# A change to a kernel

A Trainium2 kernel in raw Bass. Each change is traced through the code before it is run; then its result is given, and at the end why.

## The inputs

From the reference program:

~~~python
D_MODEL = 1024
BATCH = 1
SEQ = 256
DEPTH = 2
D_MIX = D_MODEL
HEAD_DIM = 64
A_HEADS = 6
A_DIM = A_HEADS * HEAD_DIM
IDX_HEADS = 4
IDX_DIM = 64
TOPK_MAX = 256
Q_BLOCK = 128
B_HEADS = 6
B_DK = 64
B_DV = 64
B_DIM = B_HEADS * B_DV
HGRN_CHUNK = 64
C_GROUPS = 4
C_DIM = D_MIX - A_DIM - B_DIM
C_GROUP_DIM = C_DIM // C_GROUPS
C_CHUNK = 128
ROPE_THETA = 10000.0
F_DENSE = 2816
N_EXPERTS = 8
TOP_K = 2
F_EXPERT = 3584
N_DENSE = (DEPTH + 1) // 2
N_MOE = DEPTH // 2
EPS = 1e-6
IN_WIDTHS = (A_DIM, HEAD_DIM, HEAD_DIM, IDX_HEADS * IDX_DIM, IDX_DIM, IDX_HEADS, B_HEADS * B_DK, B_HEADS * B_DK, B_HEADS * B_DV, B_HEADS * B_DV, 2 * C_DIM)
IN_DIM = sum(IN_WIDTHS)
N_HEADS = 16
HEAD_DIM_2 = D_MODEL // N_HEADS
HD = N_HEADS * HEAD_DIM_2
ROT_DIM = HEAD_DIM_2 // 4
ROPE_THETA_2 = 500000.0
N_KV_GROUPS = 2
HEADS_PER_GROUP = N_HEADS // N_KV_GROUPS
CMP_LEN = 32
CMP_STRIDE = 16
CMP_HIDDEN = 256
SLC_LEN = 64
SLC_TOPK = 16
WIN = 512
D_FF = 2816
CONV_W = 3
RMS_EPS = 1e-6
def setup_inputs(seed=0):
    out = dict(first_inputs(seed))
    for name, value in second_inputs(seed + 1).items():
        if name != "x":
            out[name + "_2"] = value
    return out
def setup_inputs(seed=0):
    import zlib
    import numpy as np
    out = dict(_drawn_inputs(seed))
    spreads = {}
    factors = {'hgrn_out_norm': 5.776,
     'gmlp_vnorm_g': 6.969,
     'gmlp_vnorm_b': 5.397,
     'gmlp_b_s': 8.0,
     'a_norm_2': 4.771,
     'a_b_f_2': 2.905,
     'a_q_gain_2': 8.0,
     'a_k_gain_2': 7.431,
     'kv_norm_2': 8.0,
     'kc_pe_2': 8.0,
     'vc_pe_2': 62.87,
     'kc_gain_2': 22.422,
     'ks_gain_2': 8.0,
     'kw_gain_2': 8.0,
     'b_norm_2': 8.0,
     'b_b_gate_2': 47.689,
     'b_q_gain_2': 8.0,
     'f_norm_2': 2.732,
     'f_conv_b_2': 5.722}
    for name, (base, spread) in spreads.items():
        noise = np.random.default_rng([zlib.crc32(name.encode()), seed]).standard_normal(out[name].shape)
        drawn = base * np.exp(spread * noise) if base else spread * noise
        out[name] = __import__('jax').numpy.asarray(drawn.astype(out[name].dtype))
    for name, factor in factors.items():
        out[name] = (out[name] * factor).astype(out[name].dtype)
    return out
~~~

## The kernel

This version passes the check below. Parts that the changes do not touch are left out, as marked.

~~~python
from contextlib import ExitStack, contextmanager
import numpy as np
import concourse.bass as bass
from concourse import mybir
F32 = mybir.dt.float32
F32R = mybir.dt.float32r
I32 = mybir.dt.int32
U32 = mybir.dt.uint32
ALU = mybir.AluOpType
ACT = mybir.ActivationFunctionType
AX = mybir.AxisListType
P = 128
D = 1024
KC = D // P
T = 256
TB = T // P
HD = 64
EPS = 1e-6
NEG = -1e30
GONE = -3e38
# ... lines 21 to 25 left out
IN_DIM = 2884
F_DENSE = 2816
N_EXPERTS, F_EXPERT = 8, 3584
HEADS2 = 16
FA_DIM = 3 * D + HEADS2
N_CMP = 15
KV_DIM = 768
NSA_DIM = D + 3 * HEADS2
MOE_SLOTS = 6 * N_EXPERTS * F_EXPERT // 512
FG = 512
NT = FG // P
# ... lines 37 to 42 left out
C_ID = 0
# ... lines 44 to 84 left out
        self.parts, self.nth, self.first, self.last, self._at = [], [], [], [], []
        n = 0
        for kind, nh, W, turn in parts:
# ... lines 88 to 112 left out
    def got(self, sem, k=1):
        self.waited[sem] = self.waited.get(sem, 0) + k
        return self._value(self.waited[sem], sem)
    def sent(self, sem, k=1):
        self.signalled[sem] = self.signalled.get(sem, 0) + k
        return self._value(self.signalled[sem], sem)
    @contextmanager
    def loop(self, n, rates):
        before = (dict(self.waited), dict(self.signalled))
# ... lines 122 to 130 left out
def build(nc, a, consts, out):
    with ExitStack() as ctx:
        def semaphore(name):
            return ctx.enter_context(nc.semaphore(name))
# ... lines 135 to 157 left out
        gain_free = semaphore("gain_free")
# ... lines 159 to 163 left out
        cmp_free = semaphore("cmp_free")
        w_used = semaphore("w_used")
# ... lines 166 to 171 left out
        x_ready = semaphore("x_ready")
# ... lines 173 to 177 left out
        heads_tr = semaphore("heads_tr")
# ... lines 179 to 207 left out
        conv_tr = semaphore("conv_tr")
        conv_sb = semaphore("conv_sb")
        raw_tr = semaphore("raw_tr")
# ... lines 211 to 217 stand in the diff
        bgate_added = semaphore("bgate_added")
        gates_sig = semaphore("gates_sig")
        lin_evac = semaphore("lin_evac")
        rows_ready = semaphore("rows_ready")
# ... lines 222 to 230 left out
        heads_ready = semaphore("heads_ready")
# ... lines 232 to 244 left out
        dup_ready = semaphore("dup_ready")
        blk_lo = semaphore("blk_lo")
        cmp_out = semaphore("cmp_out")
        kc_normed = semaphore("kc_normed")
        dve_step = semaphore("dve_step")
# ... lines 250 to 253 left out
        ld_cmp = semaphore("ld_cmp")
        ld_gain = semaphore("ld_gain")
# ... lines 256 to 260 left out
        def sb(name, shape, dt=F32):
# ... lines 262 to 266 left out
        xT_hi = sb("xT_hi", [P, KC, T], F32R)
        xT_lo = sb("xT_lo", [P, KC, T], F32R)
        aT_hi = sb("aT_hi", [P, NT, T], F32R)
        aT_lo = sb("aT_lo", [P, NT, T], F32R)
        X = sb("X", [P, TB, D])
        Zf = sb("Z", [P, TB * FA_DIM])
        mix = sb("mix", [P, TB, D])
# ... lines 274 to 277 left out
        ps = ctx.enter_context(nc.psum_tensor("ps", [P, 8, 512], F32))
        ident = const[:, C_ID:C_ID + P]
        ones = const[:, C_M01 + P:C_M01 + 2 * P]
        def zrows(width):
            return Zf[:, 0:TB * width].rearrange("p (b n) -> p b n", b=TB)
        acc = Zf[:, 0:2048].rearrange("p (b n) -> p b n", b=TB)
        H = Zf[:, 2048:4096].rearrange("p (b n) -> p b n", b=TB)
# ... lines 285 to 298 left out
        rstd = sm(2)
        stat_a = sm(32)
        stat_b = sm(32)
        rowmax, negmax, rowsum, rinv = (sm(16, i=4) for _ in range(4))
        cos1, sin1 = sm(64, b=2), sm(64, b=2)
        cos2, sin2 = sm(16, b=2), sm(16, b=2)
        cosc, sinc = sm(8), sm(8)
# ... lines 306 to 327 left out
        ar = Cut(arena)
        mod = ar(3 * D, m=3)
        a1 = ar.at
        attP = ar(1024)
# ... lines 332 to 337 left out
        attP_b = ar(1024)
        idx_rel = ar(1024)
# ... lines 340 to 342 left out
        ar.at = a1
        h_QK = ar(1536)
        h_W = ar(1536, i=2)
        ar.at = a1 + 6144
# ... lines 347 to 357 left out
        ar.at = a1 + 3072
# ... lines 359 to 362 left out
        ar.at = 0
        kvT = ar(4 * T, n=4)
        kv_v = ar(512, b=2)
        kcT = ar(32, g=2)
        vcr = ar(128, rows=N_CMP, g=2)
        b2 = ar.at
        attP2 = ar(1024)
        attT2 = ar(1024)
        qa, ka = ar(TB * HEADS2 * 66, b=2), ar(TB * HEADS2 * 66, b=2)
        attP2b, attT2b = ar(1024), ar(1024)
# ... lines 373 to 380 stand in the diff
        convT = ar(44 * 4)
        conv_rows = ar(512, j=4)
# ... lines 383 to 408 stand in the diff
        both = [("heads", 4, 66, None)] * 2
        four = [("full", 4, (b + 1) * P, "only") for b in range(TB)]
        fa = Attention(both + both + four + both + four + both + four + four, count)
# ... lines 412 to 414 left out
        def twice(x, shape):
            return x.unsqueeze(2).to_broadcast(shape)
# ... lines 417 to 425 left out
        ar.at = a1
# ... lines 427 to 443 left out
        ksg, kwg, kcg = lp[:, 144:208], lp[:, 208:272], lp[:, 272:336]
        bgate = lp[:, 336:384]
        nqg = lp[:, 384:448]
        plan = []
        def rows(w, c0, nk, f0, nf):
# ... lines 449 to 457 left out
        def linears():
# ... lines 459 to 467 left out
            for n in "kv":
                w = a[f"{n}c_w1_2"]
                s[f"{n}c"] = [(8, 256, rows(w, 0, 8, 0, 256)), (8, 256, rows(w, 8, 8, 0, 256))]
            s["nsa_in"] = linear_slots(a["b_w_in_2"][0], NSA_DIM)
            s["nsa_out"] = linear_slots(a["b_w_out_2"][0], D)
            return s
# ... lines 474 to 480 stand in the diff
        def first_slot(i):
            return max(0, 6 * i - 2)
        def gate_slot(g):
            return max(0, 3 * g - 1)
        LEN, BASE = [], {}
# ... lines 486 to 495 left out
        def _(sp):
# ... lines 497 to 499 left out
            def load(src, nk, nf):
                nonlocal n
                r = n % RAW
                if n >= RAW:
                    sp.wait_ge(w_used, n - RAW + 1)
                dst = raw[:, r, 0:nk * nf].rearrange("p (k f) -> p k f", k=nk)
                sp.dma_start(dst, src).then_inc(raw_full[r], 16)
                n += 1
# ... lines 508 to 556 left out
        def _(pool):
            counts = Counts(pool)
            got, sent = counts.got, counts.sent
            def load(dst, src, sem, **how):
                pool.dma_start(dst, src, **how).then_inc(sem, 16)
# ... lines 562 to 567 left out
            def gain_row(src):
                pool.wait_ge(gain_free, got(gain_free))
                load(gain, src.partition_broadcast(P), ld_gain)
# ... lines 571 to 606 left out
            gain_row(a["a_norm_2"][0])
            def conv_params(l):
                pool.wait_ge(conv_free, got(conv_free))
                load(conv_rows[0:44, 0:3, :], a["f_conv_w_2"][l].rearrange("j (t p) -> t j p", p=P), ld_conv)
                load(conv_rows[0:44, 3, :], a["f_conv_b_2"][l].rearrange("(t p) -> t p", p=P), ld_conv)
# ... lines 612 to 623 stand in the diff
            counts = Counts(act)
            got, sent = counts.got, counts.sent
            n, stop = [0], [ROUTED]
            def split():
# ... lines 628 to 630 left out
                if k >= HI:
                    act.wait_ge(w_used, k - HI + 1)
                act.activation(w_hi[:, k % HI, 0:LEN[k]], raw[:, r, 0:LEN[k]], ACT.Copy).then_inc(w_hi_ready, 1)
                n[0] += 1
            def upto(k):
                while n[0] <= min(k, stop[0] - 1):
                    split()
            def linear(name):
                upto(BASE[name] + len(SL[name]) - 1 + HI - 1)
            def experts(to, base):
                def silu(i, k):
                    act.wait_ge(w_used, k + 1)
# ... lines 643 to 645 left out
                def act_high():
                    act.wait_ge(to.act_tr, got(to.act_tr))
                    act.activation(aT_hi[:, :, 0:P], ps[:, 2, :].rearrange("p (j t) -> p j t", j=NT),
                                   ACT.Copy).then_inc(to.act_hi, 1)
                def gathered_high(e):
                    x0 = e % 2 * P
                    act.wait_ge(to.gathered, got(to.gathered))
                    for k in range(2):
                        act.activation(xT_hi[:, 4 * k:4 * k + 4, x0:x0 + P],
                                       ps[:, 6 + k, :].rearrange("p (c t) -> p c t", c=4),
                                       ACT.Copy).then_inc(to.xg_hi_ready, 1)
                def back_columns():
                    act.wait_ge(to.back_tr, got(to.back_tr))
                    act.activation(backT, ps[:, 3, 0:T], ACT.Copy).then_inc(to.back_sb, 1)
                def expert_rows(k):
                    act.wait_ge(w_used, k + 1)
                    act.activation(e_out.rearrange("p (k n) -> p k n", k=2), ps[:, 4:6, :],
                                   ACT.Copy).then_inc(to.out_sb, 1)
# ... lines 664 to 679 left out
                upto(base + first_slot(len(GROUPS) - 1) + 5 + HI - 1)
                act_high()
# ... lines 682 to 693 stand in the diff
                    act.activation(H[:, b, :], src[:, b, :], ACT.Square, accum_out=sumsq[:, b:b + 1]).then_inc(sumsq_ready, 1)
            def root(x, times=1):
                for _ in range(times):
                    act.wait_ge(root_in, got(root_in))
                    act.activation(x, x, ACT.Sqrt).then_inc(root_out, 1)
            def norm():
                act.wait_ge(x_ready, got(x_ready))
                square_sums(X)
                root(rstd)
                to_columns()
            def attend(at, bufs, Ts, places_of, heads=()):
                heads = iter(heads)
                def exps(i):
                    _, nh, W = at.parts[i]
# ... lines 708 to 714 left out
                def copies(i):
                    kind, nh, W = at.parts[i]
# ... lines 717 to 730 left out
                def out_high(i):
                    act.wait_ge(att_out, at.scored(i))
                    o = at.outs(i) - 1
                    hi, _ = places_of(i)
# ... lines 735 to 744 left out
            def copy_heads(dst, banks, rows_):
                act.wait_ge(heads_tr, got(heads_tr))
                for k, (bank, w) in enumerate(banks):
                    act.activation(dst[0:rows_, 512 * k:512 * k + w], ps[0:rows_, bank, 0:w], ACT.Copy).then_inc(heads_sb, 1)
# ... lines 749 to 843 left out
            act.wait_ge(x_ready, got(x_ready))
# ... lines 845 to 849 left out
            for s in (sinc, cosc):
                act.activation(s[0:N_CMP, :], s[0:N_CMP, :], ACT.Sin).then_inc(sines, 1)
# ... lines 852 to 854 left out
            act.activation(stat_b, stat_b, ACT.Exp, scale=-1.0).then_inc(lf_exp, 1)
            act.wait_ge(lf_exp, sent(lf_exp))
            act.wait_ge(lf_one, got(lf_one))
            act.activation(stat_b, stat_b, ACT.Ln).then_inc(lf_ln, 1)
# ... lines 859 to 862 left out
            def conv_layer(name):
                act.wait_ge(conv_tr, got(conv_tr))
                act.activation(convT, ps[:, 7, 0:176], ACT.Copy).then_inc(conv_sb, 1)
                norm()
                dense(name, True)
# ... lines 868 to 899 stand in the diff
        @block.tensor
        def _(pe):
# ... lines 902 to 908 left out
                return [w[:, k % of, 0:LEN[k]].rearrange("p (k f) -> p k f", k=nk)
                        for w, of in ((w_hi, HI), (w_lo, RAW))]
            def three(out_, lh, ll, rh, rl, start, stop):
# ... lines 912 to 918 stand in the diff
                while i < len(slots):
                    nk, nf, _ = slots[i]
                    per = KC // nk
                    if gi >= 2:
                        pe.wait_ge(lin_evac, got(lin_evac))
                    for part in range(per):
                        hi, lo = slot(nk)
                        for k in range(nk):
                            c = part * nk + k
                            for b in range(blocks):
                                if cond:
                                    xh, xl = (x[:, c // 2, c % 2 * P:c % 2 * P + P] for x in (xT_hi, xT_lo))
                                else:
                                    xh, xl = (x[:, c, b * P:(b + 1) * P] for x in (xT_hi, xT_lo))
# ... lines 933 to 947 stand in the diff
            def attend(at, bufs, Ts, ops):
                def transposed(i):
                    kind, nh, W = at.parts[i]
# ... lines 951 to 970 left out
                def scores(i):
                    q, k, _, heads = ops[i]
                    _, nh, W = at.parts[i]
# ... lines 974 to 982 left out
                def sums(i):
                    v = ops[i][2]
                    _, nh, W = at.parts[i]
# ... lines 986 to 1012 left out
            def dense():
                def hidden(g, m):
                    hi, lo = slot(KC)
# ... lines 1016 to 1119 left out
            for l in range(2):
# ... lines 1121 to 1132 left out
                for b in range(TB):
                    W = (b + 1) * P
# ... lines 1135 to 1161 left out
                def products(level):
                    W = h_W[:, level % 2, :]
# ... lines 1164 to 1251 left out
            pe.wait_ge(heads_ready, got(heads_ready))
# ... lines 1253 to 1264 left out
            def conv_layer(l):
                pe.wait_ge(ld_conv, 32 * (l + 1))
                for j in range(4):
                    last = pe.transpose(ps[:, 7, j * 44:(j + 1) * 44], conv_rows[0:44, j, :], ident[0:44, 0:44])
                last.then_inc(conv_tr, 1)
                pe.wait_ge(conv_sb, got(conv_sb))
                to_columns(H)
                dense()
# ... lines 1273 to 1325 stand in the diff
            def nsa_blocks(hb, copied):
                g = hb // 2
                qT = nqT[hb % 2]
# ... lines 1329 to 1342 left out
        def _(dve):
# ... lines 1344 to 1347 left out
            def split():
                k = n[0]
                dve.wait_ge(w_hi_ready, got(w_hi_ready))
                dve.tensor_tensor(w_lo[:, k % RAW, 0:LEN[k]], raw[:, k % RAW, 0:LEN[k]],
                                  w_hi[:, k % HI, 0:LEN[k]].bitcast(F32), ALU.subtract).then_inc(w_lo_ready, 1)
                n[0] += 1
            def upto(k):
                while n[0] <= min(k, stop[0] - 1):
                    split()
            def step(ins):
                ins.then_inc(dve_step, 1)
                dve.wait_ge(dve_step, sent(dve_step))
            def tt(o, x, y, op):
                step(dve.tensor_tensor(o, x, y, op))
            def ts(o, x, s1, op0, s2=None, op1=None):
                if op1 is None:
                    step(dve.tensor_scalar(o, x, s1, None, op0))
                else:
# ... lines 1366 to 1372 stand in the diff
                    nk, nf, _ = slots[i]
                    per = KC // nk
# ... lines 1375 to 1394 stand in the diff
                dve.wait_ge(sumsq_ready, got(sumsq_ready, 2))
                gains[0] += 16
                dve.wait_ge(ld_gain, gains[0])
                inv_root(rstd, sumsq, D)
                scale = gain
                if adaptive:
                    stt(mod[:, 1, :], mod[:, 1, :], 1.0, gain, ALU.add, ALU.mult)
                    scale = mod[:, 1, :]
                for b in range(TB):
                    stt(H[:, b, :], X[:, b, :], rstd[:, b:b + 1], scale, ALU.mult, ALU.mult)
                    if adaptive:
                        tt(H[:, b, :], H[:, b, :], mod[:, 0, :], ALU.add)
# ... lines 1407 to 1414 stand in the diff
                    dve.wait_ge(lin_evac, sent(lin_evac))
                return evac
            def into_residual(gate):
                def evac(gi, bank, f, nf):
# ... lines 1419 to 1424 left out
                    beat().then_inc(lin_evac, 1)
                    dve.wait_ge(lin_evac, sent(lin_evac))
                return evac
            mods = [0]
            def ada(name):
# ... lines 1430 to 1432 left out
                cb = condT.unsqueeze(2).to_broadcast([P, KC, P])
                dve.tensor_tensor(xT_lo[:, 0:4, :].rearrange("p a (b m) -> p (a b) m", b=2), cb, xT_hi[:, 0:4, :].rearrange("p a (b m) -> p (a b) m", b=2).bitcast(F32), ALU.subtract).then_inc(cond_cols, 1)
# ... lines 1435 to 1438 left out
                def evac(gi, bank, f, nf):
                    dve.tensor_tensor(flat[:, f:f + nf], flat[:, f:f + nf], ps[:, bank, 0:nf], ALU.add).then_inc(lin_evac, 1)
                    dve.wait_ge(lin_evac, sent(lin_evac))
                linear(name, evac)
            def beat():
                return dve.tensor_copy(tick[:, 1:2], tick[:, 0:1])
# ... lines 1445 to 1457 left out
            def rope(x, nh, half, cos, sin, tmp, rows_=P):
                x1, x2 = x[:, :, 0:half], x[:, :, half:2 * half]
                cb = cos.unsqueeze(1).to_broadcast([rows_, nh, half])
                sb_ = sin.unsqueeze(1).to_broadcast([rows_, nh, half])
                t = [m[:, 0:nh * half].rearrange("p (h d) -> p h d", h=nh) for m in tmp]
                for o, x_, y in ((t[0], x1, cb), (t[1], x2, sb_), (t[2], x2, cb), (t[3], x1, sb_)):
                    dve.tensor_tensor(o, x_, y, ALU.mult).then_inc(dve_step, 1)
                dve.wait_ge(dve_step, sent(dve_step, 4))
                tt(x1, t[0], t[1], ALU.subtract)
                tt(x2, t[2], t[3], ALU.add)
            def attend(at, bufs, places_of, ops):
                def maxima(i):
                    _, nh, W = at.parts[i]
# ... lines 1471 to 1475 left out
                    for h in range(nh):
                        dve.tensor_tensor_reduce(
                            out=bufs[s % 3][:, h * 256:h * 256 + W],
                            in0=ps[:, 4 * (1 - s % 2) + h % 2, (h // 2) * 256:(h // 2) * 256 + W], in1=mask,
                            scale=HD ** -0.5, scalar=GONE, op0=ALU.add, op1=ALU.max,
# ... lines 1481 to 1625 left out
            def head_norm(dst, src, nh, g, rows_=P, sq=None):
                x = src
                t = sq[0:rows_, 0:nh * HD].rearrange("p (h d) -> p h d", h=nh)
                tt(t, x, x, ALU.mult)
                step(dve.tensor_reduce(stat_a[0:rows_, 0:nh], t, AX.X, ALU.add))
                inv_root(stat_a[0:rows_, 0:nh], stat_a[0:rows_, 0:nh], HD)
                tt(dst, x, stat_a[0:rows_, 0:nh].unsqueeze(2).to_broadcast([rows_, nh, HD]), ALU.mult)
                tt(dst, dst, g[0:rows_, :].unsqueeze(1).to_broadcast([rows_, nh, HD]), ALU.mult)
# ... lines 1634 to 1647 left out
            for l in range(2):
                ada(f"ada{l}0")
                beat().then_inc(x_ready, 1)
# ... lines 1651 to 1657 stand in the diff
                             cos1[:, b, :], sin1[:, b, :], rope_t)
                for i, col in enumerate((AK, IK)):
                    step(dve.tensor_copy(k_twice[:, i], twice(z[:, :, col:col + HD], [P, TB, 2, HD])))
                dve.tensor_scalar(iw_half, z[:, :, IW:IW + IDX_HEADS], IDX_HEADS ** -0.5, None, ALU.mult).then_inc(heads_ready, 1)
                dve.wait_ge(heads_ready, sent(heads_ready))
                for b in range(TB):
                    W = (b + 1) * P
# ... lines 1665 to 1854 left out
                beat().then_inc(gain_free, 1)
                dve.wait_ge(gain_free, sent(gain_free))
            beat().then_inc(x_ready, 1)
            dve.wait_ge(x_ready, sent(x_ready))
            dve.wait_ge(sumsq_ready, got(sumsq_ready, 2))
            gains[0] += 16
            dve.wait_ge(ld_gain, gains[0])
# ... lines 1862 to 1864 left out
            beat().then_inc(gain_free, 1)
            dve.wait_ge(gain_free, sent(gain_free))
# ... lines 1867 to 1871 left out
            for b in range(TB):
                angles(posf[:, b:b + 1], inv2, 8, sin2[:, b, :], cos2[:, b, :])
            angles(posf[0:N_CMP, 2:3], inv2[0:N_CMP, :], 8, sinc[0:N_CMP, :], cosc[0:N_CMP, :])
            beat().then_inc(angles_ready, 1)
            dve.wait_ge(angles_ready, sent(angles_ready))
            beat().then_inc(x_ready, 1)
# ... lines 1878 to 1884 stand in the diff
            log_sigmoid(fa_logf, fa_logf, lf_t)
            beat().then_inc(fa_logf_ready, 1)
            dve.wait_ge(fa_logf_ready, sent(fa_logf_ready))
            for src0, dst, g in ((0, qa, qg), (D, ka, kg)):
# ... lines 1889 to 1903 left out
            beat().then_inc(heads_ready, 1)
            dve.wait_ge(heads_ready, sent(heads_ready))
# ... lines 1906 to 1911 left out
            beat().then_inc(gain_free, 1)
            dve.wait_ge(gain_free, sent(gain_free))
            linear("fa_out", into_residual(False))
            def conv_layer(name):
                beat().then_inc(x_ready, 1)
                dve.wait_ge(x_ready, sent(x_ready))
# ... lines 1918 to 1922 left out
                beat().then_inc(gain_free, 1)
                dve.wait_ge(gain_free, sent(gain_free))
            conv_layer("conv0")
            beat().then_inc(cmp_free, 1)
# ... lines 1927 to 1996 stand in the diff
            def gates_of(b, hb, kind):
                return z[:, b, D + kind * HEADS2 + 4 * hb:D + kind * HEADS2 + 4 * hb + 4]
# ... lines 1999 to 2010 left out
            beat().then_inc(gain_free, 1)
            dve.wait_ge(gain_free, sent(gain_free))
# ... lines 2013 to 2037 left out
~~~

## The check

Each version is built for the chip and then run in the instruction-level simulator with its race detector on. The run must end, and the outputs must be finite and agree with the reference within bounds. A version can fail by a data race, a semaphore race, a deadlock, NaN or inf, wrong values, a read of memory that it has not written, or a refusal by the build. The simulator fills memory that was never written with NaN and refuses most reads of bytes that still belong to an earlier tile.

## Change 1, to the kernel above

~~~diff
--- before.py
+++ after.py
@@ -211,7 +211,6 @@
         raw_sb = semaphore("raw_sb")
         blk_ready = semaphore("blk_ready")
         blk_hi = semaphore("blk_hi")
-        hid_done = semaphore("hid_done")
         hid_sb = semaphore("hid_sb")
         kc_tr = semaphore("kc_tr")
         kc_sb = semaphore("kc_sb")
@@ -373,8 +372,8 @@
         fa_sq = ar(1024)
         qTb, kTb = ([Zf[:, b * FA_DIM + 1024 * i:b * FA_DIM + 1024 * (i + 1)] for i in range(2)] for b in range(2))
         ar.at = b2 + 2048
-        nq_sq = ar(1024)
-        nrope = [ar(256) for _ in range(4)]
+        attP2d = ar(1024)
+        ar(1024)
         nqT = [ar(512), ar(512)]
         attP2c, attT2c = ar(1024), ar(1024)
         ar.at = b2
@@ -383,26 +382,32 @@
         cgate = ar(1024)
         cval = ar(1024)
         ar.at = b2
-        rawdup = ar(512, b=2)
-        rawT = ar(512)
-        pe_rows = ar(128, rows=16)
-        peT = ar(16)
-        blk32 = ar(480, l=16)
-        hidT = ar(60, c=2)
-        w2c = ar(256)
+        rawdup = [ar(512, b=2) for _ in range(2)]
+        rawT = [ar(512) for _ in range(2)]
+        pe_rows = [ar(128, rows=16) for _ in range(2)]
+        peT = [ar(16) for _ in range(2)]
+        blk32 = [ar(480, l=16) for _ in range(2)]
+        hidT = [ar(60, c=2) for _ in range(2)]
+        w2c = [ar(128) for _ in range(2)]
         kc_n = ar(128, rows=N_CMP, g=2)
         kc_t = ar(128, rows=N_CMP, g=2)
-        kv_sq = ar(512)
+        kv_sq = ar(512, i=2, b=2, h=2)
         crope = [ar(16, rows=N_CMP) for _ in range(4)]
-        krope = [ar(32) for _ in range(4)]
+        krope = [ar(32, b=2, h=2) for _ in range(4)]
         ks_twice = ar(1024, i=2, b=2, g=2, s=2)
         kc_twice = ar(256, rows=N_CMP, g=2, s=2)
+        nrope = [ar(256, b=2, h=HEADS2) for _ in range(4)]
+        zk = Zf[:, 0:TB * KV_DIM].rearrange("p (b n) -> p b n", b=TB)
+        zn = Zf[:, TB * KV_DIM:TB * (KV_DIM + NSA_DIM)].rearrange("p (b n) -> p b n", b=TB)
+        gain_n = Zf[:, 5120:6144]
+        blk_hl = [[x[:, 2 * i:2 * i + 2, :].rearrange("p a t -> p (a t)")[:, 0:480] for x in (aT_hi, aT_lo)]
+                  for i in range(2)]
         def pairs_of(bank):
             return ps[:, bank:bank + 2, :].rearrange("p k n -> p (k n)")[:, 0:768]
         def halves(x, level):
             v = x.rearrange("p (n two m) -> p n two m", two=2, m=1 << level)
             return v[:, :, 0, :], v[:, :, 1, :]
-        att_bufs, fa_bufs, nsa_bufs = (attP, idx_rel, attP_b), (attP2, fa_sq, attP2b), (attP2, nq_sq, attP2c)
+        att_bufs, fa_bufs, nsa_bufs = (attP, idx_rel, attP_b), (attP2, fa_sq, attP2b), (attP2, attP2d, attP2c)
         att_T, fa_T, nsa_T = (attT, attT_b), (attT2, attT2b), (attT2, attT2c)
         count = {"all": 0, "scored": 0, "outs": 0}
         dsa = [Attention([("full", nh, (b + 1) * P, "only") for b in range(TB) for nh in (4, 2)], count) for _ in range(2)]
@@ -474,7 +479,7 @@
         SL = linears()
         N_GROUPS = F_DENSE // DG
         ORDER = ["ada00", "in0", "out0", "ada01", "ffn0", "ada10", "in1", "out1", "ada11", "over", "moe",
-                 "fa_in", "fa_out", "conv0", "kv", "kc", "vc", "nsa_in", "nsa_out", "conv1"]
+                 "fa_in", "fa_out", "conv0", "kv", "nsa_in", "kc", "vc", "nsa_out", "conv1"]
         E_GROUPS = F_EXPERT // FG
         GROUPS = [(e, g) for e in range(N_EXPERTS) for g in range(E_GROUPS)]
         LAST = len(GROUPS) - 1
@@ -612,12 +617,12 @@
                 gain_row(a["f_norm_2"][l])
             conv_params(0)
             gain_row(a["kv_norm_2"])
-            for n in "kv":
-                pool.wait_ge(cmp_free, got(cmp_free))
-                load(pe_rows, a[f"{n}c_pe_2"].rearrange("(l s) d -> l (s d)", s=2), ld_cmp)
-                load(w2c[:, 0:128].rearrange("p (c n) -> p c n", c=2),
+            load(gain_n, a["b_norm_2"][0].partition_broadcast(P), ld_gain)
+            pool.wait_ge(cmp_free, got(cmp_free))
+            for i, n in enumerate("kv"):
+                load(pe_rows[i], a[f"{n}c_pe_2"].rearrange("(l s) d -> l (s d)", s=2), ld_cmp)
+                load(w2c[i].rearrange("p (c n) -> p c n", c=2),
                      a[f"{n}c_w2_2"].rearrange("(c p) n -> p c n", p=P), ld_cmp)
-            gain_row(a["b_norm_2"][0])
             conv_params(1)
         @block.scalar
         def _(act):
@@ -682,12 +687,12 @@
                 k = base + MOE_SLOTS - 1
                 upto(k + HI - 1)
                 expert_rows(k)
-            def to_columns(first=0):
+            def to_columns(first=0, bank=0):
                 for k in range(first // 2, 4):
                     c = max(first, 2 * k)
                     act.wait_ge(tr_psum, got(tr_psum))
                     act.activation(xT_hi[:, c:2 * k + 2, :],
-                                   ps[:, k, :].rearrange("p (k t) -> p k t", k=2)[:, c - 2 * k:2, :],
+                                   ps[:, bank + k, :].rearrange("p (k t) -> p k t", k=2)[:, c - 2 * k:2, :],
                                    ACT.Copy).then_inc(xT_hi_ready, 1)
             def square_sums(src):
                 for b in range(TB):
@@ -868,32 +873,31 @@
             conv_layer("conv0")
             norm()
             linear("kv")
-            root(stat_a[:, 0:2], 4)
-            copy_heads(kvT.rearrange("p n t -> p (n t)"), [(0, 512), (1, 512)], P)
-            for n_ in "kv":
+            to_columns(bank=4)
+            root(stat_a[:, 0:8])
+            for i in range(2):
                 act.wait_ge(raw_tr, got(raw_tr))
-                act.activation(rawT, ps[:, 2, :], ACT.Copy).then_inc(raw_sb, 1)
-                act.activation(peT, ps[:, 3, 0:16], ACT.Copy).then_inc(raw_sb, 1)
+                act.activation(rawT[i], ps[:, 4 + i, :], ACT.Copy).then_inc(raw_sb, 1)
+                act.activation(peT[i], ps[:, 6 + i, 0:16], ACT.Copy).then_inc(raw_sb, 1)
+            copy_heads(kvT.rearrange("p n t -> p (n t)"), [(4, 512), (5, 512)], P)
+            for i in range(2):
                 act.wait_ge(blk_ready, got(blk_ready))
-                act.activation(xT_hi[:, 0:2, :].rearrange("p a t -> p (a t)")[:, 0:480],
-                                         blk32.rearrange("p l n -> p (l n)"), ACT.Copy).then_inc(blk_hi, 1)
-                linear(f"{n_}c")
-                act.wait_ge(hid_done, got(hid_done))
-                for c in range(2):
-                    ins = act.activation(hidT[:, c, :], ps[:, 4 + c, 0:2 * N_CMP], ACT.Gelu_apprx_tanh)
-                ins.then_inc(hid_sb, 1)
-                if n_ == "k":
-                    root(stat_a[0:N_CMP, 0:2])
-                    act.wait_ge(kc_tr, got(kc_tr))
-                    act.activation(kcT[:, :, 0:N_CMP],
-                                             ps[:, 7, 0:32].rearrange("p (g n) -> p g n", g=2)[:, :, 0:N_CMP],
-                                             ACT.Copy).then_inc(kc_sb, 1)
-            norm()
+                act.activation(blk_hl[i][0], blk32[i].rearrange("p l n -> p (l n)"), ACT.Copy).then_inc(blk_hi, 1)
             linear("nsa_in")
             act.wait_ge(bgate_added, got(bgate_added))
-            z = zrows(NSA_DIM)
-            act.activation(z[:, :, D:NSA_DIM], z[:, :, D:NSA_DIM], ACT.Sigmoid).then_inc(gates_sig, 1)
-            root(stat_a[:, 0:16], 2)
+            act.activation(zn[:, :, D:NSA_DIM], zn[:, :, D:NSA_DIM], ACT.Sigmoid).then_inc(gates_sig, 1)
+            linear("kc")
+            root(stat_a)
+            for i in range(2):
+                act.wait_ge(w_used, BASE["kc"] + 2 * i + 2)
+                for c in range(2):
+                    ins = act.activation(hidT[i][:, c, :], ps[:, (6, 4)[i] + c, 0:2 * N_CMP], ACT.Gelu_apprx_tanh)
+                ins.then_inc(hid_sb, 1)
+            linear("vc")
+            root(stat_b[0:N_CMP, 0:2])
+            act.wait_ge(kc_tr, got(kc_tr))
+            act.activation(kcT[:, :, 0:N_CMP], ps[:, 1, 0:32].rearrange("p (g n) -> p g n", g=2)[:, :, 0:N_CMP],
+                           ACT.Copy).then_inc(kc_sb, 1)
             attend(nsa, nsa_bufs, nsa_T, nsa_places, [(nqT[0], None), (nqT[1], None), (nqT[0], 7), (nqT[1], 14)])
             linear("nsa_out")
             conv_layer("conv1")
@@ -912,7 +916,7 @@
                 pe.matmul(out_, lh, rh, start=start, stop=False)
                 pe.matmul(out_, lh, rl, start=False, stop=False)
                 return pe.matmul(out_, ll, rh, start=False, stop=stop)
-            def linear(name, blocks=TB, cond=False):
+            def linear(name, blocks=TB, cond=False, between={}):
                 f = gi = 0
                 slots = SL[name]
                 i = 0
@@ -933,15 +937,17 @@
                                 last = three(ps[:, 2 * (gi % 2) + b, 0:nf], xh, xl, hi[:, k, :], lo[:, k, :],
                                              c == 0, c == KC - 1)
                         last.then_inc(w_used, 1)
+                    if gi in between:
+                        between[gi]()
                     i += per
                     gi += 1
                 got(lin_evac, min(2, gi))
-            def to_columns(src, first=0):
+            def to_columns(src, first=0, bank=0):
                 pe.wait_ge(rows_ready, got(rows_ready))
                 for k in range(first // 2, 4):
                     for c in range(max(first, 2 * k), 2 * k + 2):
                         for b in range(TB):
-                            last = pe.transpose(ps[:, k, (c % 2) * T + b * P:(c % 2) * T + (b + 1) * P],
+                            last = pe.transpose(ps[:, bank + k, (c % 2) * T + b * P:(c % 2) * T + (b + 1) * P],
                                                 src[:, b, c * P:(c + 1) * P], ident)
                     last.then_inc(tr_psum, 1)
                 pe.wait_ge(xT_ready, got(xT_ready, 4 - first // 2))
@@ -1273,53 +1279,53 @@
             conv_layer(0)
             to_columns(H)
             linear("kv")
-            z = zrows(KV_DIM)
-            pe.wait_ge(heads_ready, got(heads_ready))
-            for i in range(4):
-                for b in range(TB):
-                    last = pe.transpose(ps[:, i // 2, (i % 2) * T + b * P:(i % 2) * T + (b + 1) * P],
-                                        ks_twice[:, i // 2, b, i % 2].rearrange("p s d -> p (s d)"), ident)
-            last.then_inc(heads_tr, 1)
+            to_columns(H, bank=4)
+            def raw_columns():
+                pe.wait_ge(dup_ready, got(dup_ready))
+                pe.wait_ge(ld_cmp, 64)
+                for i in range(2):
+                    for g in range(2):
+                        for b in range(TB):
+                            pe.transpose(ps[:, 4 + i, g * T + b * P:g * T + (b + 1) * P],
+                                         rawdup[i][:, b, g * P:(g + 1) * P], ident)
+                    pe.transpose(ps[:, 6 + i, 0:16], pe_rows[i], ident[0:16, 0:16]).then_inc(raw_tr, 1)
+            def key_columns():
+                pe.wait_ge(heads_ready, got(heads_ready))
+                pe.wait_ge(raw_sb, got(raw_sb, 4))
+                for i in range(4):
+                    for b in range(TB):
+                        last = pe.transpose(ps[:, 4 + i // 2, (i % 2) * T + b * P:(i % 2) * T + (b + 1) * P],
+                                            ks_twice[:, i // 2, b, i % 2].rearrange("p s d -> p (s d)"), ident)
+                last.then_inc(heads_tr, 1)
+            linear("nsa_in", between={0: raw_columns, 1: key_columns})
+            z = zn
             pe.wait_ge(heads_sb, got(heads_sb, 2))
-            for i, name in enumerate("kv"):
-                pe.wait_ge(dup_ready, got(dup_ready))
-                for g in range(2):
-                    for b in range(TB):
-                        pe.transpose(ps[:, 2, g * T + b * P:g * T + (b + 1) * P], rawdup[:, b, g * P:(g + 1) * P], ident)
-                pe.wait_ge(ld_cmp, 32 * (i + 1))
-                pe.transpose(ps[:, 3, 0:16], pe_rows, ident[0:16, 0:16]).then_inc(raw_tr, 1)
+            for i in range(2):
                 pe.wait_ge(blk_lo, got(blk_lo))
-                bh, bl = (x[:, 0:2, :].rearrange("p a t -> p (a t)")[:, 0:480].rearrange("p (l n) -> p l n", l=16)
-                          for x in (xT_hi, xT_lo))
+                bh, bl = (x.rearrange("p (l n) -> p l n", l=16) for x in blk_hl[i])
                 for part in range(2):
                     hi, lo = slot(8)
                     for c in range(2):
                         for k in range(8):
                             lpair = 8 * part + k
-                            last = three(ps[:, 4 + c, 0:2 * N_CMP], hi[:, k, c * P:(c + 1) * P],
+                            last = three(ps[:, (6, 4)[i] + c, 0:2 * N_CMP], hi[:, k, c * P:(c + 1) * P],
                                          lo[:, k, c * P:(c + 1) * P], bh[:, lpair, :], bl[:, lpair, :],
                                          lpair == 0, lpair == 15)
-                    if part == 0:
-                        last.then_inc(w_used, 1)
-                last.then_inc(hid_done, 1)
+                    last.then_inc(w_used, 1)
+            pe.wait_ge(lin_evac, got(lin_evac, 0))
+            for i in range(2):
                 pe.wait_ge(hid_sb, got(hid_sb))
                 for g in range(2):
                     for c in range(2):
-                        last = pe.matmul(ps[0:N_CMP, 6, g * HD:(g + 1) * HD], hidT[:, c, g * N_CMP:(g + 1) * N_CMP],
-                                         w2c[:, c * HD:(c + 1) * HD], start=c == 0, stop=c == 1)
-                        if g == c == 0:
-                            last.then_inc(w_used, 1)
+                        last = pe.matmul(ps[0:N_CMP, 2 * i, g * HD:(g + 1) * HD], hidT[i][:, c, g * N_CMP:(g + 1) * N_CMP],
+                                         w2c[i][:, c * HD:(c + 1) * HD], start=c == 0, stop=c == 1)
                 last.then_inc(cmp_out, 1)
-                if name == "k":
-                    pe.wait_ge(kc_normed, got(kc_normed))
-                    for g in range(2):
-                        last = pe.transpose(ps[:, 7, g * 16:g * 16 + N_CMP],
-                                            kc_twice[:, g].rearrange("p s d -> p (s d)"), ident[0:N_CMP, 0:N_CMP])
-                    last.then_inc(kc_tr, 1)
-                    pe.wait_ge(kc_sb, got(kc_sb))
-            to_columns(H)
-            linear("nsa_in")
-            z = zrows(NSA_DIM)
+            pe.wait_ge(kc_normed, got(kc_normed))
+            for g in range(2):
+                last = pe.transpose(ps[:, 1, g * 16:g * 16 + N_CMP],
+                                    kc_twice[:, g].rearrange("p s d -> p (s d)"), ident[0:N_CMP, 0:N_CMP])
+            last.then_inc(kc_tr, 1)
+            pe.wait_ge(kc_sb, got(kc_sb))
             pe.wait_ge(heads_ready, got(heads_ready))
             def nsa_rows(hb):
                 return [lambda h, b: z[:, b, (2 * hb + h) * P:(2 * hb + h + 1) * P]]
@@ -1366,7 +1372,7 @@
                     step(dve.tensor_scalar(o, x, s1, s2, op0, op1))
             def stt(o, x, s, y, op0, op1):
                 step(dve.scalar_tensor_tensor(o, x, s, y, op0, op1))
-            def linear(name, evac):
+            def linear(name, evac, between={}):
                 f = gi = i = 0
                 slots = SL[name]
                 while i < len(slots):
@@ -1375,20 +1381,24 @@
                     upto(BASE[name] + i + per - 1 + 2)
                     dve.wait_ge(w_used, BASE[name] + i + per)
                     evac(gi, 2 * (gi % 2), f, nf)
+                    if gi in between:
+                        between[gi]()
                     f += nf
                     i += per
                     gi += 1
-            def to_columns(first=0):
+            def to_columns(first=0, bank=0):
                 for k in range(first // 2, 4):
                     c = max(first, 2 * k)
                     dve.wait_ge(xT_hi_ready, got(xT_hi_ready))
                     dve.tensor_tensor(xT_lo[:, c:2 * k + 2, :],
-                                      ps[:, k, :].rearrange("p (k t) -> p k t", k=2)[:, c - 2 * k:2, :],
+                                      ps[:, bank + k, :].rearrange("p (k t) -> p k t", k=2)[:, c - 2 * k:2, :],
                                       xT_hi[:, c:2 * k + 2, :].bitcast(F32), ALU.subtract).then_inc(xT_ready, 1)
-            def inv_root(o, x, width):
+            def inv_root(o, x, width, overlapped=None):
                 ts(o, x, 1.0 / width, ALU.mult, EPS, ALU.add)
                 dve.reciprocal(o, o).then_inc(root_in, 1)
                 dve.wait_ge(root_in, sent(root_in))
+                if overlapped:
+                    overlapped()
                 dve.wait_ge(root_out, got(root_out))
             gains = [0]
             def norm(adaptive):
@@ -1407,8 +1417,7 @@
                 beat().then_inc(rows_ready, 1)
                 dve.wait_ge(rows_ready, sent(rows_ready))
                 to_columns()
-            def into_rows(width):
-                z = zrows(width)
+            def into_rows(z):
                 def evac(gi, bank, f, nf):
                     step(dve.tensor_copy(z[:, 0, f:f + nf], ps[:, bank, 0:nf]))
                     dve.tensor_copy(z[:, 1, f:f + nf], ps[:, bank + 1, 0:nf]).then_inc(lin_evac, 1)
@@ -1651,7 +1660,7 @@
                 dve.wait_ge(x_ready, sent(x_ready))
                 norm(True)
                 z = zrows(IN_DIM)
-                linear(f"in{l}", into_rows(IN_DIM))
+                linear(f"in{l}", into_rows(zrows(IN_DIM)))
                 for b in range(TB):
                     for c0, nh in ((AQ, 7), (IQ, 5)):
                         rope(z[:, b, c0:c0 + nh * HD].rearrange("p (h d) -> p h d", h=nh), nh, 32,
@@ -1878,7 +1887,7 @@
             dve.wait_ge(x_ready, sent(x_ready))
             dve.wait_ge(sines, got(sines, 4))
             norm(False)
-            linear("fa_in", into_rows(FA_DIM))
+            linear("fa_in", into_rows(zrows(FA_DIM)))
             z = zrows(FA_DIM)
             tt(fa_logf, z[:, :, 3 * D:FA_DIM], bf_b.unsqueeze(1).to_broadcast([P, TB, HEADS2]), ALU.add)
             lf_t = stat_b.rearrange("p (b h) -> p b h", b=2)
@@ -1927,70 +1936,90 @@
             dve.wait_ge(cmp_free, sent(cmp_free))
             beat().then_inc(x_ready, 1)
             dve.wait_ge(x_ready, sent(x_ready))
+            gains[0] += 16
             norm(False)
-            linear("kv", into_rows(KV_DIM))
-            z = zrows(KV_DIM)
-            for i, (c0, g) in enumerate(((256, ksg), (512, kwg))):
-                for b in range(TB):
-                    x = z[:, b, c0:c0 + P].rearrange("p (h d) -> p h d", h=2)
-                    head_norm(x, x, 2, g, sq=kv_sq)
-                    rope(x, 2, 8, cos2[:, b, :], sin2[:, b, :], krope)
-                    step(dve.tensor_copy(ks_twice[:, i, b], twice(x, [P, 2, 2, HD])))
+            for b in range(TB):
+                stt(H[:, b, :], X[:, b, :], rstd[:, b:b + 1], gain_n, ALU.mult, ALU.mult)
+            beat().then_inc(rows_ready, 1)
+            linear("kv", into_rows(zk))
+            to_columns(bank=4)
+            def blocked_rows(x, h):
+                return x.rearrange("p b (h d) -> p b h d", h=h)
+            def rope_of(x, cos, sin, tmp):
+                shape = [P, TB, x.shape[2], 8]
+                cb, sb_ = (y.unsqueeze(2).to_broadcast(shape) for y in (cos, sin))
+                x1, x2 = x[:, :, :, 0:8], x[:, :, :, 8:16]
+                for o, x_, y in ((tmp[0], x1, cb), (tmp[1], x2, sb_), (tmp[2], x2, cb), (tmp[3], x1, sb_)):
+                    dve.tensor_tensor(o, x_, y, ALU.mult).then_inc(dve_step, 1)
+                dve.wait_ge(dve_step, sent(dve_step, 4))
+                tt(x1, tmp[0], tmp[1], ALU.subtract)
+                tt(x2, tmp[2], tmp[3], ALU.add)
+            for i in range(2):
+                for side in range(2):
+                    step(dve.tensor_copy(
+                        rawdup[i].rearrange("p b (g s d) -> p b g s d", g=2, s=2)[:, :, :, side, :],
+                        blocked_rows(zk[:, :, i * P:(i + 1) * P], 2)))
+            beat().then_inc(dup_ready, 1)
+            keys = [blocked_rows(zk[:, :, c0:c0 + P], 2) for c0 in (256, 512)]
+            for i, x in enumerate(keys):
+                tt(kv_sq[:, i], x, x, ALU.mult)
+            step(dve.tensor_reduce(stat_a[:, 0:8], kv_sq.rearrange("p i b h d -> p (i b h) d"), AX.X, ALU.add))
+            def values():
+                for kind, c0 in enumerate((384, 640)):
+                    step(dve.tensor_copy(kv_v[:, :, kind * P:(kind + 1) * P], zk[:, :, c0:c0 + P]))
+            inv_root(stat_a[:, 0:8], stat_a[:, 0:8], HD, values)
+            for i, (x, g) in enumerate(zip(keys, (ksg, kwg))):
+                scale = stat_a[:, 4 * i:4 * i + 4].rearrange("p (b h) -> p b h", b=TB)
+                tt(x, x, scale.unsqueeze(3).to_broadcast([P, TB, 2, HD]), ALU.mult)
+                tt(x, x, g.unsqueeze(1).unsqueeze(1).to_broadcast([P, TB, 2, HD]), ALU.mult)
+                rope_of(x, cos2, sin2, krope)
+                for side in range(2):
+                    step(dve.tensor_copy(ks_twice[:, i, :, :, side, :], x))
             beat().then_inc(heads_ready, 1)
-            dve.wait_ge(heads_ready, sent(heads_ready))
-            for kind, c0 in enumerate((384, 640)):
-                step(dve.tensor_copy(kv_v[:, :, kind * P:(kind + 1) * P], z[:, :, c0:c0 + P]))
-            for i, name in enumerate("kv"):
-                for g in range(2):
-                    for s in range(2):
-                        step(dve.tensor_copy(rawdup[:, :, g * P + s * HD:g * P + (s + 1) * HD],
-                                           z[:, :, i * P + g * HD:i * P + (g + 1) * HD]))
-                beat().then_inc(dup_ready, 1)
-                dve.wait_ge(dup_ready, sent(dup_ready))
-                dve.wait_ge(raw_sb, got(raw_sb, 2))
-                for s in range(2):
-                    part = slice(s * HD, (s + 1) * HD)
-                    for g in range(2):
-                        src = rawT[part, g * T:(g + 1) * T].rearrange("p (n l s) -> p s l n", l=8, s=2)[:, s, :, :]
+            def blocks():
+                dve.wait_ge(raw_sb, got(raw_sb, 4))
+                for i in range(2):
+                    for side in range(2):
+                        part = slice(side * HD, (side + 1) * HD)
+                        src = rawT[i][part, :].rearrange("p (g n l s) -> p s l g n", g=2, l=8, s=2)[:, side]
                         for half in range(2):
-                            o = blk32[part, 8 * half:8 * half + 8, g * N_CMP:(g + 1) * N_CMP]
-                            tt(o, src[:, :, half:half + N_CMP],
-                               peT[part, 8 * half:8 * half + 8].unsqueeze(2).to_broadcast([HD, 8, N_CMP]), ALU.add)
-                beat().then_inc(blk_ready, 1)
-                dve.wait_ge(blk_ready, sent(blk_ready))
-                dve.wait_ge(blk_hi, got(blk_hi))
-                bh, bl = (x[:, 0:2, :].rearrange("p a t -> p (a t)")[:, 0:480] for x in (xT_hi, xT_lo))
-                dve.tensor_tensor(bl, blk32.rearrange("p l n -> p (l n)"), bh.bitcast(F32), ALU.subtract).then_inc(blk_lo, 1)
-                dve.wait_ge(blk_lo, sent(blk_lo))
-                upto(BASE[f"{name}c"] + 1 + 2)
-                dve.wait_ge(w_used, BASE[f"{name}c"] + 2)
+                            o = blk32[i][part, 8 * half:8 * half + 8, :].rearrange("p l (g n) -> p l g n", g=2)
+                            w = peT[i][part, 8 * half:8 * half + 8].unsqueeze(2).unsqueeze(2)
+                            tt(o, src[:, :, :, half:half + N_CMP], w.to_broadcast([HD, 8, 2, N_CMP]), ALU.add)
+                    beat().then_inc(blk_ready, 1)
+                for i in range(2):
+                    dve.wait_ge(blk_hi, got(blk_hi))
+                    dve.tensor_tensor(blk_hl[i][1], blk32[i].rearrange("p l n -> p (l n)"),
+                                      blk_hl[i][0].bitcast(F32), ALU.subtract).then_inc(blk_lo, 1)
+            linear("nsa_in", into_rows(zn), between={0: blocks})
+            z = zn
+            dve.tensor_tensor(z[:, :, D:NSA_DIM], z[:, :, D:NSA_DIM], bgate.unsqueeze(1).to_broadcast([P, TB, 3 * HEADS2]), ALU.add).then_inc(bgate_added, 1)
+            q = blocked_rows(z[:, :, 0:D], HEADS2)
+            tt(mix[:, :, :], z[:, :, 0:D], z[:, :, 0:D], ALU.mult)
+            step(dve.tensor_reduce(stat_a, mix[:, :, :].rearrange("p b (h d) -> p (b h) d", d=HD), AX.X, ALU.add))
+            upto(BASE["vc"] + 1)
+            inv_root(stat_a, stat_a, HD)
+            for b in range(TB):
+                scale = stat_a[:, HEADS2 * b:HEADS2 * b + HEADS2]
+                tt(q[:, b], q[:, b], scale.unsqueeze(2).to_broadcast([P, HEADS2, HD]), ALU.mult)
+                tt(q[:, b], q[:, b], nqg.unsqueeze(1).to_broadcast([P, HEADS2, HD]), ALU.mult)
+            rope_of(q, cos2, sin2, nrope)
+            upto(BASE["vc"] + 1 + 2)
+            dve.wait_ge(cmp_out, got(cmp_out))
+            o6 = [ps[0:N_CMP, 2 * i, 0:P].rearrange("p (g d) -> p g d", g=2) for i in range(2)]
+            step(dve.tensor_copy(kc_n, o6[0]))
+            tt(kc_t, kc_n, kc_n, ALU.mult)
+            stat_c = stat_b[0:N_CMP, 0:2]
+            step(dve.tensor_reduce(stat_c, kc_t, AX.X, ALU.add))
+            def values_compressed():
                 dve.wait_ge(cmp_out, got(cmp_out))
-                o6 = ps[0:N_CMP, 6, 0:P].rearrange("p (g d) -> p g d", g=2)
-                if name == "k":
-                    step(dve.tensor_copy(kc_n, o6))
-                    head_norm(kc_n, kc_n, 2, kcg, N_CMP, kc_t.rearrange("p g d -> p (g d)"))
-                    rope(kc_n, 2, 8, cosc[0:N_CMP, :], sinc[0:N_CMP, :], crope, N_CMP)
-                    step(dve.tensor_copy(kc_twice, twice(kc_n, [N_CMP, 2, 2, HD])))
-                    beat().then_inc(kc_normed, 1)
-                    dve.wait_ge(kc_normed, sent(kc_normed))
-                    dve.wait_ge(kc_sb, got(kc_sb))
-                    beat().then_inc(cmp_free, 1)
-                    dve.wait_ge(cmp_free, sent(cmp_free))
-                else:
-                    step(dve.tensor_copy(vcr, o6))
-            beat().then_inc(gain_free, 1)
-            dve.wait_ge(gain_free, sent(gain_free))
-            beat().then_inc(x_ready, 1)
-            dve.wait_ge(x_ready, sent(x_ready))
-            norm(False)
-            linear("nsa_in", into_rows(NSA_DIM))
-            z = zrows(NSA_DIM)
-            dve.tensor_tensor(z[:, :, D:NSA_DIM], z[:, :, D:NSA_DIM], bgate.unsqueeze(1).to_broadcast([P, TB, 3 * HEADS2]), ALU.add).then_inc(bgate_added, 1)
-            dve.wait_ge(bgate_added, sent(bgate_added))
-            for b in range(TB):
-                x = z[:, b, 0:D].rearrange("p (h d) -> p h d", h=HEADS2)
-                head_norm(x, x, HEADS2, nqg, sq=nq_sq)
-                rope(x, HEADS2, 8, cos2[:, b, :], sin2[:, b, :], nrope)
+                step(dve.tensor_copy(vcr, o6[1]))
+            inv_root(stat_c, stat_c, HD, values_compressed)
+            tt(kc_n, kc_n, stat_c.unsqueeze(2).to_broadcast([N_CMP, 2, HD]), ALU.mult)
+            tt(kc_n, kc_n, kcg[0:N_CMP, :].unsqueeze(1).to_broadcast([N_CMP, 2, HD]), ALU.mult)
+            rope(kc_n, 2, 8, cosc[0:N_CMP, :], sinc[0:N_CMP, :], crope, N_CMP)
+            step(dve.tensor_copy(kc_twice, twice(kc_n, [N_CMP, 2, 2, HD])))
+            beat().then_inc(kc_normed, 1)
             beat().then_inc(heads_ready, 1)
             dve.wait_ge(heads_ready, sent(heads_ready))
             dve.wait_ge(gates_sig, got(gates_sig))
~~~

### Trace

1. Hunks in order.
   - Semaphores: `hid_done` goes.
   - Arena: `nq_sq` becomes `attP2d` plus a spare 1024. The compression buffers become pairs, and `nrope` moves behind them. `zk`, `zn`, `gain_n` are views of `Zf`; `blk_hl` is a view of `aT_hi`/`aT_lo`.
   - `ORDER`: `nsa_in` comes before `kc`, `vc`.
   - Pool: `gain_n` loads on `ld_gain`; one `cmp_free` wait; four `ld_cmp` loads.
   - ACT: `to_columns` takes a bank; roots are merged; the order is raw, heads, blocks, `linear("nsa_in")`, `linear("kc")`, Gelu, `linear("vc")`.
   - PE: `linear` takes `between`; a second `to_columns` uses banks 4-7; compression uses banks 4-7, then 0, 1, 2.
   - DVE: `between`, `overlapped`, one norm with two scalings, batched head norms, `blocks`.

2. Arena. From `b2` the new pairs end at 1024+1024+256+32+960+120+256+128+128+512+64+128+1024+256+1024 = 6936 floats. The FA layout from `b2` takes at least 2048+4224+2048+1024 = 9344, so nothing grows. `nqT` (4096 to 5120) covers part of `kv_sq`, `crope`, `krope` and part of `ks_twice`, all read before the head transposes. `w2c` (3416 to 3672) lies in the spare. Closed.

3. `Zf`. `zk` is 0:1536, `zn` 1536:3680, `H` 2048:4096, `gain_n` 5120:6144. Does the `zn` evacuation hit `H` while PE still reads it? DVE waits `w_used` of the first nsa_in group, which PE issues after the transposes of `H`. The Trainium skill says MATMULs start and complete in program order. The second write of `H` follows DVE's four `xT_hi_ready` waits, which follow the first transposes. Closed.

4. Gains. `gains[0] += 16` before `norm(False)`, plus the one inside, waits for both loads together. One `gain_free` beat and one `gain_row` were removed, so the counts agree. `cmp_free`: one beat, one wait. `ld_cmp`: 4 x 16 = 64. Closed.

5. Banks. Transposes into 4-7 are read by ACT and DVE, and PE waits for four `xT_ready` increments. Raw columns reuse 4-7 afterwards; `key_columns` waits `raw_sb` 4 before banks 4 and 5. `kc` uses 6 and 7 after `raw_sb`; `vc` uses 4 and 5 after `heads_sb` 2. `pe.wait_ge(lin_evac, got(lin_evac, 0))` covers every nsa_in evacuation before banks 0, 1, 2 are reused. Gelu waits `w_used` at `BASE["kc"] + 2 * i + 2`, incremented by the last matmul of each block. Closed.

6. Operands. `blocks` uses [64, 8, 2, 15], and the rope and key operations use [P, 2, nh, 8] or [P, 2, 2, 64]: three free dims, against the three 3-D patterns the Trainium skill names for tensor_tensor. Both inputs start on the same partition. Closed.

7. Own-engine waits. Several beats lose their `sent`, for example `beat().then_inc(rows_ready, 1)` and the first `heads_ready`, so a later DVE wait asks for one less than its own beat. PE's `got` counts stay exact. The beats for `kc_normed` and then `heads_ready` write `tick` back to back with no wait. The Trainium skill describes stale same-engine reads, not reordered writes; this stays a minor doubt.

8. Weight splits. Let N = `BASE["nsa_in"]`. On ACT, `linear("kv")` runs `upto(BASE[name] + len(SL[name]) - 1 + HI - 1)`, so high parts exist up to slot N+HI-2. ACT then does `to_columns(bank=4)`, the root, two `raw_tr` waits, and `copy_heads`, which waits `heads_tr`. None of these calls `split`; the next is in `linear("nsa_in")`, after the block copies. How many slots does PE need before `heads_tr`?

9. Slot shape. `linear_slots` is left out. A slot holds 2048 elements: `MOE_SLOTS` gives six slots for 3 x 4096 elements, and `kc` is (8, 256). `per = KC // nk` and two-part groups exist because a 512-wide group has nk = 4 and per = 2. For width 1072 this gives groups 512, 512, 48 with slots (N, N+1), (N+2, N+3), N+4.

10. Trips. DVE's `linear("kv")` ends with `upto(N - 1 + 2)`, so low parts exist for N and N+1. PE runs group 0, then `raw_columns`; DVE has sent `dup_ready`; ACT copies the raw columns and waits `heads_tr`. DVE finishes the keys, sends `heads_ready`, and enters `linear("nsa_in", ...)` with `upto(BASE[name] + i + per - 1 + 2)` = `upto(N + 3)`. That needs the high part of N+3. PE's group 1 needs N+2 and N+3 and precedes `key_columns`, the only source of the `heads_tr` increment that ACT waits for here. So N+3 must already be split: HI-2 >= 3, HI >= 5. With HI of 3 or 4, DVE waits `w_hi_ready`, PE waits the low part, and ACT waits `heads_tr`: a cycle.

11. Can HI be 5? HI's value is left out, so bound it. Before ACT leaves `linear("kv")` it reads `raw` slot N+HI-2, whose load waits `w_used` N+HI-1-RAW. PE cannot pass N until ACT copies the transposes, so HI <= RAW+1; HI = 5 needs RAW >= 4. `raw` and `w_lo` have RAW slots on the same bytes and `w_hi` has HI, at 8192 bytes each: 9 x 8192 = 73728 bytes. Others: `xT` 16384, `aT` 8192, `X` 8192, `Zf` 24704, `mix` 8192, arena at least (1696+9344) x 4 = 44160, together 109824. The sum is 183552, below the roughly 212992 bytes the Trainium skill gives as usable on trn2. So the space does not rule out HI = 5; that HI is 3 or 4 is only likely.

12. Does another group shape escape? With 256-wide groups, group 0 asks `upto(N + 2)`. DVE's `blocks` and ACT's block copies then need HI >= 4, so HI = 4 would run and HI = 3 would still stall. The printed two-part code and the 512-wide banks speak for step 9.

13. Remaining order. After nsa_in, ACT's `linear("kc")` reaches `vc`'s second slot for HI >= 3, which serves DVE's `upto(BASE["vc"] + 1)`; the roots match one for one. No second fault there.

14. Weighing. Buffers, banks and counts close. The one heavy finding is the split order: ACT waits for `heads_tr` before splitting the weights that PE needs to reach it. It holds on every schedule if HI <= 4 with 512-wide groups, though HI and `linear_slots` are unseen. The forecast is a hang in the first part of nsa_in.

Verdict before the run: it deadlocks (chance of passing: 36 in 100).

### Result

The version deadlocked.

~~~text
DeadlockException: Deadlock detected!
simulate(): machine quiescent with 47 timeline(s) still parked — deadlock:
  core 0 I-1773: parked on SemWait { wait: SyncWait { sync_type: semaphore, id: 146, ant_name: Some("w_used"), wait_mode: sem_ge_imm, wait_value: Some(842), wait_reg: None }, receive_overhead_ns: 0 }
  core 0 I-1914: parked on SemWait { wait: SyncWait { sync_type: semaphore, id: 144, ant_name: Some("conv_free"), wait_mode: sem_ge_imm, wait_value: Some(2), wait_reg: None }, receive_overhead_ns: 8 }
  core 0 I-21950: parked on SemWait { wait: SyncWait { sync_type: semaphore, id: 137, ant_name: Some("w_lo_ready"), wait_mode: sem_ge_imm, wait_value: Some(842), wait_reg: None }, receive_overhead_ns: 29 }
~~~

## Why change 1 failed

Another version passed the same check. Against the failing version:

~~~diff
--- before.py
+++ after.py
@@ -875,10 +875,12 @@
             linear("kv")
             to_columns(bank=4)
             root(stat_a[:, 0:8])
+            upto(BASE["nsa_in"] + 3)
             for i in range(2):
                 act.wait_ge(raw_tr, got(raw_tr))
                 act.activation(rawT[i], ps[:, 4 + i, :], ACT.Copy).then_inc(raw_sb, 1)
                 act.activation(peT[i], ps[:, 6 + i, 0:16], ACT.Copy).then_inc(raw_sb, 1)
+            upto(BASE["nsa_in"] + 4)
             copy_heads(kvT.rearrange("p n t -> p (n t)"), [(4, 512), (5, 512)], P)
             for i in range(2):
                 act.wait_ge(blk_ready, got(blk_ready))
@@ -1941,6 +1943,7 @@
             for b in range(TB):
                 stt(H[:, b, :], X[:, b, :], rstd[:, b:b + 1], gain_n, ALU.mult, ALU.mult)
             beat().then_inc(rows_ready, 1)
+            dve.wait_ge(rows_ready, sent(rows_ready))
             linear("kv", into_rows(zk))
             to_columns(bank=4)
             def blocked_rows(x, h):
@@ -1960,6 +1963,7 @@
                         rawdup[i].rearrange("p b (g s d) -> p b g s d", g=2, s=2)[:, :, :, side, :],
                         blocked_rows(zk[:, :, i * P:(i + 1) * P], 2)))
             beat().then_inc(dup_ready, 1)
+            dve.wait_ge(dup_ready, sent(dup_ready))
             keys = [blocked_rows(zk[:, :, c0:c0 + P], 2) for c0 in (256, 512)]
             for i, x in enumerate(keys):
                 tt(kv_sq[:, i], x, x, ALU.mult)
@@ -1976,6 +1980,7 @@
                 for side in range(2):
                     step(dve.tensor_copy(ks_twice[:, i, :, :, side, :], x))
             beat().then_inc(heads_ready, 1)
+            dve.wait_ge(heads_ready, sent(heads_ready))
             def blocks():
                 dve.wait_ge(raw_sb, got(raw_sb, 4))
                 for i in range(2):
@@ -1987,6 +1992,7 @@
                             w = peT[i][part, 8 * half:8 * half + 8].unsqueeze(2).unsqueeze(2)
                             tt(o, src[:, :, :, half:half + N_CMP], w.to_broadcast([HD, 8, 2, N_CMP]), ALU.add)
                     beat().then_inc(blk_ready, 1)
+                    dve.wait_ge(blk_ready, sent(blk_ready))
                 for i in range(2):
                     dve.wait_ge(blk_hi, got(blk_hi))
                     dve.tensor_tensor(blk_hl[i][1], blk32[i].rearrange("p l n -> p (l n)"),
@@ -2020,6 +2026,7 @@
             rope(kc_n, 2, 8, cosc[0:N_CMP, :], sinc[0:N_CMP, :], crope, N_CMP)
             step(dve.tensor_copy(kc_twice, twice(kc_n, [N_CMP, 2, 2, HD])))
             beat().then_inc(kc_normed, 1)
+            dve.wait_ge(kc_normed, sent(kc_normed))
             beat().then_inc(heads_ready, 1)
             dve.wait_ge(heads_ready, sent(heads_ready))
             dve.wait_ge(gates_sig, got(gates_sig))
~~~

ACT's `linear("kv")` splits high parts only up to slot `BASE["nsa_in"]`+HI-2. Its next split is in `linear("nsa_in")`, placed after `copy_heads(...)`, which waits `heads_tr`.

The `heads_tr` increment that this wait needs comes from PE's `key_columns`, after group 1 of nsa_in. With two slots per 512-wide group, group 1 needs the low part of slot +3. DVE asks for it in group 0 by `upto(BASE[name] + i + per - 1 + 2)` and blocks on `w_hi_ready`. ACT waits for PE, PE for DVE, DVE for ACT.

PE's wait is `w_lo_ready` 842, slot index 841. The same value on `w_used` is most likely the weight loader held behind it; the pool's `conv_free` wait for 2 is only downstream. ACT's and DVE's waits are not among the lines printed. If "over" has as many slots as "moe" (336 by `MOE_SLOTS`; the count of "over" is not printed), the base is likely 838, so 841 is +3 and HI is likely 4.

The repair calls `upto(BASE["nsa_in"] + 3)` before the `raw_tr` waits and `upto(BASE["nsa_in"] + 4)` before `copy_heads`. This cures the cycle. The deciding rule is the code's semaphore order. A chip (not run) would hang too, since the Trainium skill's page on hangs lists unsatisfiable semaphore waits as a cause.

The trace in hindsight. Step 10 decided it: ACT waits `heads_tr`, PE waits for group 1's low part, DVE waits for the high part of +3. Steps 8 and 9 prepared it.

The space sum of step 11 recounts to 183552 bytes, and step 2's arena to 6936 floats.

Steps 9, 11 and 12 rested on left-out HI and `linear_slots`. The stall at 842 fits HI of 4, not 3, with two-slot groups if the base is 838, and the repair's `+ 3` agrees. Step 7's doubt about beats without a wait was not tested by this stop, which the weight order alone explains.

To carry over. When an engine that splits weights ahead is given a new wait on work done between groups of a later linear, count the last slot it has split against the last slot the other engines need before that wait can be met.
